# A change to a kernel

A Trainium2 kernel in raw Bass. Each change is traced through the code before it is run; then its result is given, and at the end why.

## The inputs

From the reference program:

~~~python
D_MODEL = 1024
BATCH = 1
SEQ = 256
DEPTH = 1
MOBA_HEADS = 8
MOBA_HEAD_DIM = 64
MOBA_BLOCK = 256
MOBA_TOPK = 3
MOBA_Q_CHUNK = 32
GLA_HEADS = 4
GLA_DK = D_MODEL // 2 // GLA_HEADS
GLA_DV = D_MODEL // GLA_HEADS
GLA_GATE_RANK = 16
GLA_GATE_TAU = 16.0
GLA_CHUNK = 64
T5_BUCKETS = 32
T5_MAX_DIST = 128
D_FF = 4 * D_MODEL
EPS = 1e-6
MOBA_WIDTH = MOBA_HEADS * MOBA_HEAD_DIM
GLA_K_WIDTH = GLA_HEADS * GLA_DK
GLA_V_WIDTH = GLA_HEADS * GLA_DV
IN_SPLIT_SIZES = (MOBA_WIDTH, MOBA_WIDTH, MOBA_WIDTH,
                  GLA_K_WIDTH, GLA_K_WIDTH, GLA_V_WIDTH, GLA_GATE_RANK, GLA_V_WIDTH,
                  D_MODEL, D_MODEL)
IN_SPLIT_POINTS = tuple(sum(IN_SPLIT_SIZES[:i + 1]) for i in range(len(IN_SPLIT_SIZES) - 1))
D_IN = sum(IN_SPLIT_SIZES)
DEPTH_2 = 2
N_EVEN = (DEPTH_2 + 1) // 2
N_ODD = DEPTH_2 // 2
RMS_EPS = 1e-6
LN_EPS = 1e-5
W_A = D_MODEL
CONV_K = 31
A_GROUPS = 8
H_B = 4
DQK_B = D_MODEL // (2 * H_B)
DV_B = D_MODEL // H_B
W_B = H_B * DV_B
def setup_inputs(seed=0):
    out = dict(first_inputs(seed))
    for name, value in second_inputs(seed + 1).items():
        if name != "x":
            out[name + "_2"] = value
    return out
def setup_inputs(seed=0):
    import zlib
    import numpy as np
    out = dict(_drawn_inputs(seed))
    spreads = {}
    factors = {'moba_q_norm_g': 5.94,
     'moba_k_norm_g': 7.471,
     'even_conv_b_2': 3.439,
     'even_gn_b_2': 6.295,
     'even_hn_g_2': 2.911,
     'odd_g_q_2': 8.0,
     'odd_g_kv_2': 4.124}
    for name, (base, spread) in spreads.items():
        noise = np.random.default_rng([zlib.crc32(name.encode()), seed]).standard_normal(out[name].shape)
        drawn = base * np.exp(spread * noise) if base else spread * noise
        out[name] = jnp.asarray(drawn.astype(out[name].dtype))
    for name, factor in factors.items():
        out[name] = (out[name] * factor).astype(out[name].dtype)
    return out
~~~

## The kernel

This version passes the check below. Parts that the changes do not touch are left out, as marked.

~~~python
import math
from contextlib import ExitStack
import concourse.bass as bass
from concourse import mybir
F32 = mybir.dt.float32
F32R = mybir.dt.float32r
I32 = mybir.dt.int32
ALU = mybir.AluOpType
ACT = mybir.ActivationFunctionType
AX = mybir.AxisListType
P = 128
TOK = 256
NT = TOK // P
D = 1024
# ... lines 15 to 34 left out
def program(nc, A, out):
    ctx = ExitStack()
    with ctx:
        def sb(name, shape, dt=F32, c=ctx):
            return c.enter_context(nc.sbuf_tensor(name, shape, dt))
        sems = {}
        def sem(name):
            if name not in sems:
                sems[name] = ctx.enter_context(nc.semaphore(name))
            return sems[name]
        w_in, e_in, o_in = A["w_in"][0], A["even_w_in_2"][0], A["odd_w_in_2"][0]
# ... lines 46 to 65 left out
        for n in range(2):
            chunk(f"bm{n}", A["w_branch_moba"][0], 512 * n, 512, 4, "ym")
            chunk(f"bg{n}", A["w_branch_gla"][0], 512 * n, 512, 8, "yg")
        for part in (range(0, 4), range(4, 8)):
            for n in range(2):
                chunk(f"wo{n}", A["w_out"][0], 512 * n, 512, 8, "mix", part)
        for n in range(8):
            chunk(f"up{n}", A["w_up"][0], 512 * n, 512, 8, "n2")
        for n in range(2):
            chunk(f"dn{n}", A["w_down"][0], 512 * n, 512, 32, "u")
        if STAGES >= 2:
            for name, n0 in [("ea0", 0), ("eg", 7168), ("eb0", 1024), ("ea1", 512), ("eb1", 1536), ("eq", 3072), ("ek", 3584),
# ... lines 78 to 80 left out
            for part in (range(8, 16), range(0, 4), range(4, 8)):
                for n in range(2):
                    chunk(f"ey{n}", A["even_w_out_2"][0], 512 * n, 512, 16, "ey", part)
        if STAGES >= 3:
            ukv, uq = A["odd_w_ukv_2"][0], A["odd_w_uq_2"][0]
# ... lines 86 to 95 left out
            chunk("ofd", A["odd_w_fd_2"][0], 0, 512, 4, "fr")
            for n in range(2):
                chunk(f"oy{n}", A["odd_w_out_2"][0], 512 * n, 512, 12, "oy")
# ... lines 99 to 101 left out
        AUX = [("vec",)] + split_keys("n1", 8) + [("bias",)]
        AUX += [("qkT", w, j) for w in range(2) for j in range(2)]
        AUX += [("glT",), ("qk0", 0), ("qk0", 1)] + [("qk1", p, i) for i in range(2) for p in range(2)]
        AUX += [("gz", 0), ("gz", 1)]
        AUX += [("pt", i) for i in range(6)]
        AUX += [("gqT", 0), ("gqT", 1), ("gkT", 0), ("gkT", 1)]
        AUX += [("pv", 0), ("pv", 1), ("kdt", 0), ("kdt", 1), ("ga", 0), ("ga", 1)]
        AUX += [("kv", j, i) for j in range(3) for i in range(2)]
        AUX += [("o", t, i) for t in range(2) for i in range(2)]
        AUX += split_keys("ym", 4) + split_keys("yg", 8) + split_keys("mix", 8) + split_keys("n2", 8)
        AUX += split_keys("u", 32)
# ... lines 113 to 119 stand in the diff
            AUX += split_keys("eh", 8) + split_keys("ea", 8)
        if STAGES >= 3:
            AUX += split_keys("on", 8) + split_keys("cq", 3) + split_keys("ckv", 2) + [("krT",)]
            AUX += [("dft", g) for g in range(4)] + split_keys("fr", 4) + [("knT", j) for j in range(4)]
            AUX += [("qnT", j) for j in range(4)] + [("qrT", j) for j in range(2)]
            for h in range(8):
                AUX += [("os", h)] + [("opt", h - 1)] * (h >= 1) + [("opv", (h - 3) // 2)] * (h >= 3 and h % 2)
            AUX += [("opt", 7), ("opv", 3)] + split_keys("yd", 4) + split_keys("yc", 8)
        PLACE = {key: i for i, key in enumerate(AUX)}
        SPLITS = {key: i for i, key in enumerate(k for k in AUX if k[0] == "tr")}
        raw = [sb(f"raw{i}", [P, UNIT]) for i in range(RAW)]
# ... lines 131 to 133 left out
        XN = sb("XN", [P, NT, D])
        a_hi, a_lo = sb("a_hi", [P, 8, TOK], F32R), sb("a_lo", [P, 8, TOK], F32R)
        b_hi, b_lo = sb("b_hi", [P, 12, TOK], F32R), sb("b_lo", [P, 12, TOK], F32R)
        ident = sb("ident", [P, P])
# ... lines 138 to 167 left out
        def flat(ap):
            while len(ap.shape) > 2:
                ap = ap.rearrange("p a b -> p (a b)") if len(ap.shape) == 3 else \
                    ap.rearrange("p a b c -> p (a b c)") if len(ap.shape) == 4 else \
                    ap.rearrange("p a b c d -> p (a b c d)")
            return ap
# ... lines 174 to 177 left out
        onehot = flat(GQK[0:33, 0, 0:1])
        ST = [flat(B0[:, :, :]).rearrange("p (h v) -> p h v", h=4),
              flat(B1[:, 0:4]).rearrange("p (h v) -> p h v", h=4),
              flat(B1[:, 4:8]).rearrange("p (h v) -> p h v", h=4)]
        QD = flat(QKN[:, 0]).rearrange("p (h c) -> p h c", h=4)
        KI = flat(QKN[:, 1]).rearrange("p (h c) -> p h c", h=4)
        KD = QKT[:, 0]
        KDT = flat(QKT[:, 1]).rearrange("p (t h d) -> p t h d", t=2, h=4)
        OG = PR[:, 0:2048].rearrange("p (t n) -> p t n", t=2)
        GA = PR[:, 2048:3072].rearrange("p (t h c) -> p t h c", t=2, h=4)
        SGO = flat(PT[:, 0:16]).rearrange("p (t n) -> p t n", t=2)
        YM = GQK[:, 0]
        SG = flat(T[:, :, :, :]).rearrange("p (w t n) -> p w t n", w=2, t=2)
# ... lines 191 to 196 left out
        c3 = ExitStack()
        if STAGES >= 2:
            AV = sb("AV", [P, NT, D], c=c3)
            EQK = sb("EQK", [P, 2, NT, 512], c=c3)
            EQT = sb("EQT", [P, 2, 4, TOK], c=c3)
            EV = sb("EV", [P, NT, 4, 258], c=c3)
            ETMP = sb("ETMP", [P, NT, 512], c=c3)
            WS = sb("WS", [P, 2, D], c=c3)
            SOB = sb("SOB", [P, NT, D], c=c3)
            gng, gnb = sb("gng", [P, D], c=c3), sb("gnb", [P, D], c=c3)
            gates = sb("gates", [P, NT, 2, 2, 4], c=c3)
            gbias = sb("gbias", [P, 16], c=c3)
            rone = sb("rone", [4, 2, TOK], c=c3)
            mcol = sb("mcol", [P, 2, 2, NT, 4], c=c3)
            den = sb("den", [P, 4, 2, NT], c=c3)
# ... lines 212 to 223 stand in the diff
            YTMP = AV
            wcv_in = SOB[0:31, 0]
            FW = SOB[0:31, 1, 0:512].rearrange("p (w c) -> p w c", w=2)
            STEP, PAD = 98, 15
            F_ROWS = ((0, 0, PAD, P - PAD), (0, STEP - PAD, 0, PAD + P - STEP),
                      (1, 0, PAD + P - STEP, STEP - PAD), (1, 2 * STEP - PAD - P, 0, 2 * P - 2 * STEP + PAD))
            I_COLS = ((0, 0, STEP), (STEP, 0, P - STEP), (0, P - STEP, 2 * STEP - P), (2 * STEP - P, 0, TOK - 2 * STEP))
            FROM = (((0, 0),), ((0, 1), (1, 2)), ((1, 3),))
            INTO = (((0, 0), (1, 1)), ((1, 2), (2, 3)))
            def spectrum(b, w):
                return SOB[:, b, 512 * w:512 * w + 512] if b < 2 else junk[:, 512 * w:512 * w + 512]
            BLOCKS = ((0, 0, 0, 0, 256), (0, 1, 256, 128, 128), (1, 0, 0, 0, 128), (1, 1, 128, 0, 256))
            RF, RX = XN[0:4, 0, 0:512].rearrange("p (d t) -> p d t", d=2), XN[0:4, 0, 512:1024].rearrange("p (d t) -> p d t", d=2)
            RG, RM = XN[0:4, 1, 0:512].rearrange("p (d t) -> p d t", d=2), XN[0:4, 1, 512:1024].rearrange("p (d t) -> p d t", d=2)
        c3.close()
# ... lines 239 to 269 left out
        def bank(key):
            return aux[PLACE[key] % 4]
        def aux_wait(e, key):
            i = PLACE[key]
            e.wait_ge(sem(f"aux_ready{i % 4}"), i // 4 + 1)
        def aux_free(ins, key):
            ins.then_inc(sem(f"aux_free{PLACE[key] % 4}"), 1)
        def aux_done(e, key):
            i = PLACE[key]
            e.wait_ge(sem(f"aux_free{i % 4}"), i // 4 + 1)
# ... lines 280 to 327 left out
        def halves(key):
            return bank(key)[:, :].rearrange("p (k t) -> p k t", k=2)
        block = ctx.enter_context(nc.Block())
        @block.sync
        def _(sp):
            for n in range(2):
                cs = slice(512 * n, 512 * n + 512)
                sp.dma_start(H[:, :, cs], A["x"][0].rearrange("(t p) d -> p t d", p=P)[:, :, cs]
# ... lines 336 to 349 left out
        def _(pool):
            chain = Chain(pool, "pool_chain")
            pool.memset(vec_in[:, :], 0.0).then_inc(sem("vec_zero"), 1)
            chain(pool.memset(ident[:, :], 0.0))
            pool.affine_select(out=ident[:, :], in_=ident[:, :], compare_op=ALU.not_equal, fill=1.0, base=0,
                               pattern=[[-1, P]], channel_multiplier=1).then_inc(sem("ident"), 1)
            pool.wait_ge(sem("vec_zero"), 1)
            chain(pool.memset(t5x[:, :], NEG))
            pool.dma_start(t5x[0:32, :], A["t5_bias"]).then_inc(sem("t5_in"), 16)
            pool.dma_start(onehot, A["onehot"]).then_inc(sem("t5_in"), 16)
            pool.dma_start(gup[:, :], A["gla_gate_up"][0]).then_inc(sem("gup_in"), 16)
            for name, key in VEC_LOADS[1::2]:
                r, n = VEC_ROWS[name]
                pool.dma_start(vec_in[r:r + n, :], A[key][0].rearrange("(r c) -> r c", c=P)).then_inc(sem("vec_in_pool"), 16)
            aux_done(pool, ("bias",))
            pool.dma_start(A["skew"][:, 0], bias_rows).then_inc(sem("bias_out"), 16)
            pool.wait_ge(sem("bias_out"), 16)
            one = bass.AP(tensor=A["skew"].tensor, offset=A["skew"].offset, ap=[[512 * P, 8], [0, P - 1], [1, 384]])
            pool.dma_start(A["skew"][:, 1:P, 0:384], one).then_inc(sem("skew_out"), 16)
            pool.wait_ge(sem("skew_out"), 16)
            for a in range(2):
                src = bass.AP(tensor=A["skew"].tensor, offset=A["skew"].offset + 512 * P * a + P - 1,
                              ap=[[511, P], [1024 * P, 4], [1, TOK]])
                pool.dma_start(B1[:, 4 * a:4 * a + 4], src).then_inc(sem("bias_in"), 16)
            for t in range(NT):
                aux_done(pool, ("ga", t))
                chain(pool.affine_select(out=GA[:, t], in_=GA[:, t], compare_op=ALU.is_ge, fill=0.0, base=0,
                                         pattern=[[0, 4], [1, P]], channel_multiplier=-1))
                pool.memset(GA[0:64, t, :, 64:128], 0.0).then_inc(sem("ga_masked"), 1)
# ... lines 379 to 385 stand in the diff
                    pool.dma_start(FW[:, :, P * a:P * a + P], rows[0:31, :, 0:P]).then_inc(sem("wcv_in"), 16)
                for j, (_, p0, r0, n) in enumerate(F_ROWS):
# ... lines 388 to 401 stand in the diff
                        v = DW[:, h, d].rearrange("p (b c) -> p b c", b=3)[:, 0:3:2]
# ... lines 403 to 408 stand in the diff
                pool.wait_ge(sem("h_out"), 2 * NT)
                pool.dma_start(pos_i[:, :], A["positions_2"][0].rearrange("(t p) -> p t", p=P),
                               allow_slow_non_contiguous=True).then_inc(sem("pos_in"), 16)
                pool.dma_start(invf[:, :], A["inv_freq"].partition_broadcast(P)).then_inc(sem("pos_in"), 16)
                pool.dma_start(dft_s[:, :], A["dft_s"].rearrange("(t p) n -> p t n", p=P)).then_inc(sem("dft_in"), 16)
                pool.dma_start(dft_c[:, :], A["dft_c"].rearrange("a p n -> p a n")).then_inc(sem("dft_in"), 16)
                pool.dma_start(post2[:, :], A["odd_g_post_2"][0].partition_broadcast(P)).then_inc(sem("post_in"), 16)
        @block.scalar
        def _(act):
            chain = Chain(act, "act_chain")
            at = [0]
# ... lines 420 to 424 left out
            def pump(c, ahead=SPLIT - 1):
                last = min(CH[CI[c]]["units"][-1] + ahead, len(UN) - 1)
                while at[0] <= last:
                    u = at[0]
                    act.wait_ge(sem(f"raw_in{u % RAW}"), 16 * (u // RAW + 1))
                    if u >= SPLIT:
                        act.wait_ge(sem("units_used"), u - SPLIT + 1)
                    act.activation(w_view(whi[u % SPLIT], u), w_view(raw[u % RAW], u), ACT.Copy
                                   ).then_inc(sem("hi_done"), 1)
                    at[0] += 1
            def split_hi(name, ks, g=None):
                for j in range(ks[0] // 2, (ks[-1] + 2) // 2):
                    key = ("tr", name, j)
                    aux_wait(act, key)
                    for i in range(min(2, ks[-1] + 1 - 2 * j)):
                        hi = act_tile(name, 2 * j + i)[0]
                        if g is None:
                            ins = act.activation(hi, halves(key)[:, i], ACT.Copy)
                        else:
                            ins = act.activation(hi, halves(key)[:, i], ACT.Copy, scale=g(2 * j + i))
                    ins.then_inc(sem("hi_split"), 1)
            def rstd(ap, n, eps=0):
                use("natural_log_exp_and_others")
                chain(act.activation(ap, ap, ACT.Ln, scale=1.0 / n, bias=epsc[0:ap.shape[0], eps:eps + 1]))
                return act.activation(ap, ap, ACT.Exp, scale=-0.5)
# ... lines 450 to 458 left out
            def copy_out(c, dst, t, func=ACT.Copy, scale=1.0):
# ... lines 460 to 462 left out
                acc_free(act.activation(dst, acc_of(c, t), func, scale=scale), c)
            act.wait_ge(sem("vec_zero"), 1)
            for name, key in VEC_LOADS[0::2]:
                r, n = VEC_ROWS[name]
                act.dma_start(vec_in[r:r + n, :], A[key][0].rearrange("(r c) -> r c", c=P)).then_inc(sem("vec_in"), 16)
            for name, key in (("mq", "moba_q_norm_g"), ("mk", "moba_k_norm_g")):
                r = VEC_ROWS[name][0]
                for i in range(2):
                    act.dma_start(vec_in[r:r + 1, 64 * i:64 * i + 64], A[key]).then_inc(sem("vec_in"), 16)
# ... lines 472 to 474 left out
            aux_done(act, ("vec",))
# ... lines 476 to 480 left out
            for w, c in enumerate(("mq", "mk")):
                pump(c)
                for t in range(NT):
                    acc_wait(act, c, t)
                    act.activation(QKN[:, w, t], acc_of(c, t), ACT.Square, scale=rms(0, t)).then_inc(sem("q_square"), 1)
                act.wait_ge(sem("q_sum"), 2 * w + 2)
                rstd(flat(qst[:, w]), 64).then_inc(sem("q_rstd"), 1)
# ... lines 488 to 496 left out
            aux_wait(act, ("glT",))
# ... lines 498 to 509 left out
            for j in range(2):
                aux_wait(act, ("gz", j))
# ... lines 512 to 522 left out
            act.activation(T4, T3, ACT.Exp, scale=-1.0 / 16).then_inc(sem("g_exp"), 1)
            act.wait_ge(sem("g_rest"), 1)
            act.activation(T2, T2, ACT.Exp, scale=1.0 / 16).then_inc(sem("g_exp"), 1)
# ... lines 526 to 528 left out
            for i in range(6):
                aux_wait(act, ("pt", i))
# ... lines 531 to 534 left out
            for t in range(NT):
                aux_wait(act, ("kdt", t))
                aux_free(act.activation(flat(KDT[:, t]), bank(("kdt", t))[:, :], ACT.Copy), ("kdt", t))
            for t in range(NT):
                aux_wait(act, ("ga", t))
# ... lines 540 to 544 left out
            for t in range(NT):
                for i in range(2):
                    aux_wait(act, ("o", t, i))
# ... lines 548 to 554 left out
            rstd(flat(gst[:, :]), 256).then_inc(sem("g_rstd"), 1)
# ... lines 556 to 579 left out
            for n in range(9):
                if n < 8:
                    pump(f"up{n}")
                    for t in range(NT):
                        copy_out(f"up{n}", RL[:, n % 2, t], t, ACT.Relu, rms(1, t))
# ... lines 585 to 588 left out
            if STAGES >= 2:
# ... lines 590 to 614 left out
                for t in range(NT):
                    copy_out("ea0", AV[:, t, 0:512], t, scale=rms(2, t))
                pump("eb0")
                use("natural_log_exp_and_others")
                aux_wait(act, ("gat", 1))
                chain(act.activation(flat(RX), bank(("gat", 1))[0:4, :], ACT.Abs))
                chain(act.activation(flat(RX), flat(RX), ACT.Exp, scale=-1.0))
                act.activation(flat(RX), flat(RX), ACT.Ln, bias=epsc[0:4, 2:3]).then_inc(sem("eg_ln"), 1)
                for t in range(NT):
                    copy_out("eb0", ETMP[:, t], t, ACT.Sigmoid, rms(2, t))
                for n in range(2):
                    key = ("ws", 0, n)
                    aux_wait(act, key)
                    aux_free(act.activation(WS[:, 0, 512 * n:512 * n + 512], bank(key)[:, :], ACT.Copy, scale=64.0), key)
                for n in range(2):
                    key = ("ws", 1, n)
                    aux_wait(act, key)
# ... lines 632 to 642 stand in the diff
                    copy_out("eb1", ETMP[:, t], t, ACT.Sigmoid, rms(2, t))
# ... lines 644 to 660 stand in the diff
                def turned_heads(w):
                    for j in range(2):
                        aux_wait(act, ("eqT", w, j))
                        aux_free(act.activation(EQT[:, w, 2 * j:2 * j + 2], halves(("eqT", w, j)), ACT.Copy,
                                                scale=(1.0, 128.0 ** -0.5)[w]), ("eqT", w, j))
                def group_rstd(i):
                    act.wait_ge(sem("bn_done"), i + 1)
                    rstd(bag[:, 8 * i:8 * i + 8, 1], 1, eps=1).then_inc(sem("bn_rstd"), 1)
                def conv_silu(i):
                    use("silu_and_others")
                    for t in range(NT):
# ... lines 672 to 674 left out
                def numerators(h):
                    act.wait_ge(sem("den"), h + 1)
                    for t in range(NT):
                        aux_free(act.activation(HM[:, t, 256 * h:256 * h + 256], bank(("num", h, 0, t))[:, 0:256],
                                                ACT.Copy, scale=den[:, h, 0, t:t + 1]), ("num", h, 0, t))
# ... lines 680 to 693 left out
                for t in range(NT):
                    copy_out("ev0", EV[:, t, 0:2, 0:256], t, scale=rms(2, t))
# ... lines 696 to 698 left out
                for t in range(NT):
                    copy_out("ev1", EV[:, t, 2:4, 0:256], t, scale=rms(2, t))
# ... lines 701 to 705 left out
                for t in range(NT):
                    aux_done(act, ("num", 3, 1, t))
# ... lines 708 to 712 left out
                rstd(flat(est[:, :]), 256).then_inc(sem("h_rstd"), 1)
# ... lines 714 to 726 left out
            if STAGES >= 3:
# ... lines 728 to 730 left out
                for w, (c, n) in enumerate((("oq", 384), ("okv", 256))):
                    pump(c)
                    for t in range(NT):
                        acc_wait(act, c, t)
                        act.activation(junk[:, 512 * t:512 * t + n], acc_of(c, t)[:, 0:n], ACT.Square, scale=rms(3, t),
                                       accum_out=cst[:, w, t:t + 1])
                        if w == 1:
                            act.activation(KR0[:, t], acc_of(c, t)[:, 256:320], ACT.Copy, scale=rms(3, t))
                        ins = act.activation(XN[:, t, 384 * w:384 * w + n], acc_of(c, t)[:, 0:n], ACT.Copy,
                                             scale=rms(3, t))
# ... lines 741 to 759 left out
                def keys(n):
                    pump(f"oc{n}")
                    for t in range(NT):
                        acc_wait(act, f"oc{n}", t)
                        act.activation(KN[:, t, 2 * n:2 * n + 2],
                                       acc_of(f"oc{n}", t).rearrange("p (h w d) -> p h w d", h=2, w=2)[:, :, 0],
                                       ACT.Copy, scale=cst[:, 1, t:t + 1]).then_inc(sem("kn_copied"), 1)
                gate("oz0", lambda t: SZC[:, t, 0:512])
                for g in range(4):
                    aux_wait(act, ("dft", g))
# ... lines 770 to 781 left out
                for j in range(4):
                    aux_wait(act, ("qnT", j))
                    aux_free(act.activation(QNT[:, 2 * j:2 * j + 2], halves(("qnT", j)), ACT.Copy, scale=192.0 ** -0.5),
                             ("qnT", j))
                for j in range(2):
                    aux_wait(act, ("qrT", j))
# ... lines 788 to 791 left out
                def exponentials(h):
                    aux_wait(act, ("os", h))
# ... lines 794 to 798 left out
                def turned(h):
                    aux_wait(act, ("opt", h))
# ... lines 801 to 810 left out
        def _(dve):
            chain = Chain(dve, "dve_chain")
            at = [0]
            def pump(c, ahead=SPLIT - 1, between=None):
                last = min(CH[CI[c]]["units"][-1] + ahead, len(UN) - 1)
                while at[0] <= last:
                    u = at[0]
                    at[0] += 1
                    if u not in BY_POOL:
                        lo_part(dve, u).then_inc(sem("lo_done"), 1)
                        if between:
                            between()
            def split_lo(name, ks, g=None):
                for j in range(ks[0] // 2, (ks[-1] + 2) // 2):
                    key = ("tr", name, j)
                    aux_wait(dve, key)
# ... lines 827 to 846 left out
            aux_wait(dve, ("vec",))
# ... lines 848 to 852 left out
            aux_wait(dve, ("bias",))
# ... lines 854 to 869 left out
            for w in range(2):
                for j in range(2):
                    key = ("qkT", w, j)
                    aux_wait(dve, key)
# ... lines 874 to 877 left out
            for p in range(2):
                key = ("qk0", p)
                aux_wait(dve, key)
# ... lines 881 to 885 left out
            for i in range(2):
                for p in range(2):
                    key = ("qk1", p, i)
                    hs = slice(4 * p + 2 * i, 4 * p + 2 * i + 2)
                    aux_wait(dve, key)
# ... lines 891 to 906 left out
            dve.tensor_tensor_scan(flat(T3), rmask[:, :], flat(T2), 0.0, ALU.mult, ALU.add).then_inc(sem("g_cum"), 1)
# ... lines 908 to 913 left out
            dve.reciprocal(flat(pst[:, 2]), flat(pst[:, 1])).then_inc(sem("p_recip"), 1)
            dve.wait_ge(sem("g_exp"), 1)
            chain(dve.tensor_copy(edl[:, :, :], T1.rearrange("p h (j e) -> p h j e", e=64)[:, :, :, 63]))
            for j in range(2):
                hs = slice(2 * j, 2 * j + 2)
                aux_wait(dve, ("gqT", j))
# ... lines 920 to 922 left out
            for j in range(2):
                hs = slice(2 * j, 2 * j + 2)
                aux_wait(dve, ("gkT", j))
# ... lines 926 to 931 left out
            for t in range(NT):
                aux_wait(dve, ("pv", t))
# ... lines 934 to 938 left out
            for j in range(3):
                for i in range(2):
                    key = ("kv", j, i)
                    aux_wait(dve, key)
# ... lines 943 to 967 left out
            for n in range(2):
                cs = slice(512 * n, 512 * n + 512)
                pump(f"bm{n}")
                for t in range(NT):
                    acc_done(dve, f"gm{n}", t)
                    acc_wait(dve, f"bm{n}", t)
                    acc_free(dve.tensor_tensor(MX[:, t, cs], acc_of(f"bm{n}", t), SG[:, 0, t, cs], ALU.mult), f"bm{n}")
# ... lines 975 to 977 left out
                for t in range(NT):
                    acc_done(dve, f"gg{n}", t)
                    acc_wait(dve, f"bg{n}", t)
                    acc_free(dve.tensor_tensor(MTMP, acc_of(f"bg{n}", t), SG[:, 1, t, cs], ALU.mult), f"bg{n}")
                    acc_done(dve, f"bg{n}", t)
                    acc_done(dve, f"bm{n}", t)
                    ins = dve.tensor_tensor(MX[:, t, cs], MX[:, t, cs], MTMP, ALU.add)
# ... lines 985 to 1011 left out
            if STAGES >= 2:
# ... lines 1013 to 1021 left out
                for t in range(NT):
                    acc_wait(dve, "eg", t)
                    for d in range(2):
                        ins = dve.scalar_tensor_tensor(out=gates[:, t, :, d],
# ... lines 1026 to 1028 left out
                                                       op0=ALU.mult, op1=ALU.add)
# ... lines 1030 to 1032 left out
                ins = dve.tensor_scalar(flat(RF), bank(("gat", 1))[0:4, :], 0.0, None, ALU.min)
                aux_free(ins, ("gat", 1))
                aux_done(dve, ("gat", 1))
                chain(dve.tensor_tensor(flat(RF), flat(RF), flat(RX), ALU.subtract))
                dve.tensor_tensor_scan(RX[:, 0], rone[:, 0], RF[:, 0], 0.0, ALU.mult, ALU.add)
                chain(dve.tensor_tensor_scan(RX[:, 1, ::-1], rone[:, 0], RF[:, 1, ::-1], 0.0, ALU.mult, ALU.add))
                aux_wait(dve, ("gat", 0))
                aux_free(dve.tensor_tensor(flat(RG), bank(("gat", 0))[0:4, :], flat(RX), ALU.subtract), ("gat", 0))
                aux_done(dve, ("gat", 0))
                dve.tensor_tensor_scan(RM[:, 0], RG[:, 0], rone[:, 1], 0.0, ALU.max, ALU.add)
                chain(dve.tensor_tensor_scan(RM[:, 1, ::-1], RG[:, 1, ::-1], rone[:, 1], 0.0, ALU.max, ALU.add))
                dve.tensor_tensor(flat(RF), flat(RX), flat(RM), ALU.add).then_inc(sem("m_rows"), 1)
                def gate_values(n):
                    cs = slice(512 * n, 512 * n + 512)
                    for t in range(NT):
                        acc_done(dve, f"ea{n}", t)
# ... lines 1049 to 1062 stand in the diff
                    for t in range(NT):
                        key = ("cvT", n, t)
                        aux_wait(dve, key)
                        aux_free(dve.tensor_tensor(AV[:, t, cs], bank(key)[:, :], cvb[:, cs], ALU.add), key)
                def group_stats(i):
                    for t in range(NT):
                        aux_done(dve, ("cvT", i, t))
                        for g in range(4):
                            ins = dve.bn_stats(bst[:, 8 * i + 4 * t + g], AV[:, t, P * (4 * i + g):P * (4 * i + g + 1)])
                    chain(ins)
                    for g in range(8):
                        ins = dve.bn_aggr(bag[:, 8 * i + g], bst[:, 8 * i + g])
                    ins.then_inc(sem("bn_done"), 1)
                def group_norm(i):
                    dve.wait_ge(sem("gn_in"), 32)
                    dve.wait_ge(sem("bn_rstd"), i + 1)
                    cs = slice(512 * i, 512 * i + 512)
# ... lines 1080 to 1084 left out
                    for t in range(NT):
                        ins = dve.tensor_tensor(AV[:, t, cs], AV[:, t, cs], gng[:, cs], ALU.mult)
                    chain(ins)
                    for t in range(NT):
                        dve.tensor_tensor(AV[:, t, cs], AV[:, t, cs], gnb[:, cs], ALU.add).then_inc(sem("gn_out"), 1)
                def conv_out(i):
                    cs = slice(512 * i, 512 * i + 512)
                    for t in range(NT):
                        acc_done(dve, f"ez{i}", t)
                        dve.wait_ge(sem("gn_silu"), 2 * i + t + 1)
                        dve.tensor_tensor(AV[:, t, cs], XN[:, t, cs], SZA[:, t, cs], ALU.mult
                                          ).then_inc(sem("ya_ready"), 1)
                def denominators(h):
                    banks = [(d, t) for d in range(2) for t in range(NT)]
                    for d, t in banks:
                        aux_wait(dve, ("num", h, d, t))
                        ins = dve.tensor_tensor(den[:, h, d, t:t + 1], bank(("num", h, d, t))[:, 256:257],
                                                mcol[:, 1, d, t, h:h + 1], ALU.max)
                    chain(ins)
                    for d, t in banks:
                        one = den[:, h, d, t:t + 1]
                        ins = dve.scalar_tensor_tensor(out=one, in0=bank(("num", h, d, t))[:, 256:257], scalar=-1.0,
# ... lines 1107 to 1110 left out
                    for t in range(NT):
                        dve.wait_ge(sem("den"), h + 1)
                        aux_done(dve, ("num", h, 0, t))
                        hs = HM[:, t, 256 * h:256 * h + 256]
                        aux_free(dve.scalar_tensor_tensor(out=hs, in0=bank(("num", h, 1, t))[:, 0:256],
                                                          scalar=den[:, h, 1, t:t + 1], in1=hs,
                                                          op0=ALU.mult, op1=ALU.add), ("num", h, 1, t))
                def gate_product(n):
                    cs = slice(512 * n, 512 * n + 512)
                    for t in range(NT):
                        acc_done(dve, f"eo{n}", t)
                        acc_done(dve, f"ew{n}", t)
                        ins = dve.tensor_tensor(SOB[:, t, cs], SOB[:, t, cs], ETMP[:, t], ALU.mult)
                        ins.then_inc(sem("etmp_used"), 1)
                def heads_gated(n):
                    dve.wait_ge(sem("h_rstd"), 1)
                    dve.wait_ge(sem("etmp_used"), 2 * n + 2)
                    for t in range(NT):
                        for h in (2 * n, 2 * n + 1):
                            hs = slice(256 * h, 256 * h + 256)
                            ins = dve.scalar_tensor_tensor(out=HM[:, t, hs], in0=HM[:, t, hs], scalar=est[:, t, h:h + 1],
                                                           in1=SOB[:, t, hs], op0=ALU.mult, op1=ALU.mult)
# ... lines 1133 to 1138 stand in the diff
                aux_wait(dve, ("mcol",))
                dve.tensor_scalar(flat(mcol[:, 0]), bank(("mcol",))[:, 0:16], -1.0, None, ALU.mult)
                aux_free(dve.tensor_copy(flat(mcol[:, 1]), bank(("mcol",))[:, 16:32]), ("mcol",))
# ... lines 1142 to 1150 stand in the diff
                group_norm(0)
                pump("ev0", 3)
                group_stats(1)
                pump("ev1", 2)
                for h in range(4):
                    key = ("kq", h)
                    aux_wait(dve, key)
                    dve.wait_ge(sem("dw_masked"), 2 * h + 2)
                    for d, st, o, a, n in BLOCKS:
                        ins = dve.tensor_tensor(DW[:, h, d, o:o + n], DW[:, h, d, o:o + n],
                                                halves(key)[:, st, a:a + n], ALU.mult)
                    aux_free(ins, key)
# ... lines 1163 to 1184 left out
                def times_gain(c, n, i, g, tmp):
                    if n == 0:
                        dve.wait_ge(sem("post_in"), 16 * (i + 1))
                    for t in range(NT):
                        dve.wait_ge(sem("y_squared"), 4 * i + 2 * n + t + 1)
                        cs = slice(512 * n, 512 * n + 512)
                        acc_free(dve.tensor_tensor(tmp[:, t, cs], acc_of(f"{c}{n}", t), g[:, cs], ALU.mult), f"{c}{n}")
                def add_normed(c, i, tmp):
                    dve.wait_ge(sem("y_rstd"), i + 1)
                    for n in range(2):
                        cs = slice(512 * n, 512 * n + 512)
                        for t in range(NT):
                            acc_done(dve, f"{c}{n}", t)
                            dve.scalar_tensor_tensor(out=H[:, t, cs], in0=tmp[:, t, cs], scalar=yrms[:, i, t:t + 1],
                                                     in1=H[:, t, cs], op0=ALU.mult, op1=ALU.add
# ... lines 1200 to 1204 left out
            if STAGES >= 3:
# ... lines 1206 to 1215 left out
                for w in range(2):
                    k, a = flat(turns[:, w]), flat(ang[:, :])
                    chain(dve.tensor_scalar(k, a, 1.0 / (2 * math.pi), 0.25 * w, ALU.mult, ALU.add))
                    chain(dve.tensor_scalar(k, k, magic, magic, ALU.add, ALU.subtract))
                    u = flat(trig[:, w])
                    chain(dve.scalar_tensor_tensor(out=u, in0=k, scalar=-C1, in1=a, op0=ALU.mult, op1=ALU.add))
                    chain(dve.scalar_tensor_tensor(out=u, in0=k, scalar=-C2, in1=u, op0=ALU.mult, op1=ALU.add))
                    chain(dve.scalar_tensor_tensor(out=u, in0=k, scalar=-C3, in1=u, op0=ALU.mult, op1=ALU.add))
                    chain(dve.tensor_scalar(k, u, 0.5 * math.pi * w, 3.1415925, ALU.add, ALU.min))
# ... lines 1225 to 1256 left out
                def key_tiles(j):
                    aux_wait(dve, ("knT", j))
                    aux_free(dve.tensor_copy(KNT[:, 2 * j:2 * j + 2], halves(("knT", j))), ("knT", j))
                pump("oz0")
                aux_wait(dve, ("krT",))
# ... lines 1262 to 1289 left out
                def heads_out(p):
                    key = ("opv", p)
                    aux_wait(dve, key)
# ... lines 1293 to 1299 left out
                for h in range(8):
                    aux_wait(dve, ("os", h))
                    dve.tensor_reduce(omx[:, h], halves(("os", h)), AX.X, ALU.max, negate=True).then_inc(sem("o_max"), 1)
# ... lines 1303 to 1317 left out
        def _(pe):
# ... lines 1319 to 1348 left out
            def take(key):
                assert AUX[order[0]] == key, (AUX[order[0]], key)
                i = order[0]
                order[0] += 1
                if i >= 4:
                    pe.wait_ge(sem(f"aux_free{i % 4}"), i // 4)
                return aux[i % 4]
            def give(ins, key):
                ins.then_inc(sem(f"aux_ready{PLACE[key] % 4}"), 1)
# ... lines 1358 to 1367 left out
            pe.wait_ge(sem("ident"), 1)
# ... lines 1369 to 1405 left out
            def logits(out_ap, p, hp, t, ns):
                rows = slice(64 * p, 64 * p + 64)
# ... lines 1408 to 1480 left out
            for j in range(3):
                rows = slice(64 * (j % 2), 64 * (j % 2) + 64)
# ... lines 1483 to 1492 left out
            for t in range(NT):
                pe.wait_ge(sem("ga_masked"), t + 1)
                for i in range(2):
                    b = take(("o", t, i))
                    for h in (2 * i, 2 * i + 1):
                        cs = slice(TOK * (h % 2), TOK * (h % 2) + TOK)
                        ins = pe.matmul(b[:, cs], GA[:, t, h], GV[:, t, 256 * h:256 * h + 256], start=True, stop=False,
                                        skip_group_check=True)
                        for j in (2 * t, 2 * t + 1):
# ... lines 1502 to 1504 left out
                            ins = pe.matmul(b[r0:r0 + 64, cs], QD[:, h, 64 * j:64 * j + 64], ST[j - 1][:, h],
                                            start=False, stop=True, skip_group_check=True)
                    give(ins, ("o", t, i))
            product("gm0")
            for t in range(NT):
                aux_done(pe, ("pv", t))
# ... lines 1511 to 1551 left out
            if STAGES >= 2:
# ... lines 1553 to 1560 left out
                for k in range(2):
                    b = take(("gat", k))
                    for d in range(2):
                        for t in range(NT):
                            ins = pe.transpose(b[0:4, TOK * d + P * t:TOK * d + P * t + P], gates[:, t, k, d], ident[:, :])
                    give(ins, ("gat", k))
                pe.wait_ge(sem("wcv_in"), 48)
                for w in range(2):
                    for n in range(2):
                        b = take(("ws", w, n))
                        give(pe.matmul(b[:, :], FW[:, w, 1::2],
                                       wcv_in[:, 512 * n:512 * n + 512], start=True, stop=True), ("ws", w, n))
                product("ea1")
                def transformed(n):
                    pe.wait_ge(sem("u_gated"), 2 * n + 2)
                    for i in range(3):
                        b = take(("fx", n, i))
                        for t, j in FROM[i]:
                            ins = pe.matmul(b[:, :], FT[:, j, 1::2], AV[:, t, 512 * n:512 * n + 512],
# ... lines 1580 to 1598 stand in the diff
                for g, R in enumerate((RG, RF)):
                    for d in range(2):
                        for t in range(NT):
# ... lines 1602 to 1611 stand in the diff
                def turn_heads(w, c):
                    for t in range(NT):
                        acc_done(pe, c, t)
                    for j in range(2):
                        b = take(("eqT", w, j))
                        for i in range(2):
                            for t in range(NT):
                                k = 2 * j + i
                                ins = pe.transpose(b[:, TOK * i + P * t:TOK * i + P * t + P],
                                                   EQK[:, w, t, P * k:P * k + P], ident[:, :])
                        give(ins, ("eqT", w, j))
                turn_heads(0, "eq")
# ... lines 1624 to 1627 left out
                for w in range(2):
                    for j in range(2):
                        aux_done(pe, ("eqT", w, j))
                for h in range(4):
                    b = take(("kq", h))
                    for st in range(NT):
                        ins = pe.matmul(b[:, TOK * st:TOK * st + TOK], EQT[:, 1, h, P * st:P * st + P], EQT[:, 0, h],
                                        start=True, stop=True)
                    give(ins, ("kq", h))
                product("ev1", 2, 4)
                pe.wait_ge(sem("even_consts"), 1)
                def numerators(h):
                    for t in range(NT):
                        acc_done(pe, f"ev{h // 2}", t)
                    aux_done(pe, ("kq", h))
                    for d in range(2):
                        for t in range(NT):
                            b = take(("num", h, d, t))
                            src = {(0, 0): [(0, 0)], (0, 1): [(1, 0), (2, 1)], (1, 0): [(0, 0), (1, 1)],
                                   (1, 1): [(2, 1)]}[d, t]
                            for i, (blk, st) in enumerate(src):
                                ins = pe.matmul(b[:, 0:257], DW[:, h, d, P * blk:P * blk + P], EV[:, st, h, 0:257],
                                                start=i == 0, stop=i == len(src) - 1)
                            give(ins, ("num", h, d, t))
# ... lines 1652 to 1671 left out
            if STAGES >= 3:
                def turn_pairs(key, src):
                    b = take(key)
                    for i in range(2):
                        for t in range(NT):
                            ins = pe.transpose(b[:, TOK * i + P * t:TOK * i + P * t + P], src(i, t), ident[:, :])
                    give(ins, key)
# ... lines 1679 to 1759 left out
                for h in range(8):
                    b = take(("os", h))
                    rows = slice(64 * (h % 2), 64 * (h % 2) + 64)
# ... lines 1763 to 1803 left out
def kernel(**inputs):
# ... lines 1805 to 1810 left out
    A = {name: nc.dram_tensor("in_" + name, a.shape, mybir.dt.from_np(a.dtype), kind="ExternalInput").ap()
         for name, a in arrays.items()}
    A["skew"] = nc.dram_tensor("skew", (8, P, 512), F32, kind="Internal").ap()
# ... lines 1814 to 1817 left out
~~~

## The check

Each version is built for the chip and then run in the instruction-level simulator with its race detector on. The run must end, and the outputs must be finite and agree with the reference within bounds. A version can fail by a data race, a semaphore race, a deadlock, NaN or inf, wrong values, a read of memory that it has not written, or a refusal by the build. The simulator fills memory that was never written with NaN and refuses most reads of bytes that still belong to an earlier tile. The race detector takes semaphore waits and drains, with what follows from them, as order. Queue order serves between TensorE's matmuls and transposes, except in the row-tile case below; on another engine it does not order a compute instruction's write after an earlier compute instruction's read, whatever the distance. It also counts as data races, when nothing orders them, two engines on one PSUM bank and 32-partition quadrant, reads included; two matmuls from different row tiles of one tiling mode into one bank and quadrant; and two Pool instructions in which different Q7 cores both read or both write the same 16 partitions, the cores being counted from each operand's start partition. A wait on an engine's compute instruction covers its earlier compute instructions. Most reads of SBUF or PSUM bytes last written under another tensor's name are refused, padding included.

## Change 1, to the kernel above

~~~diff
--- before.py
+++ after.py
@@ -113,7 +113,7 @@
         if STAGES >= 2:
             AUX += split_keys("en", 8) + [("gat", 0), ("gat", 1)] + [("ws", w, n) for w in range(2) for n in range(2)]
             AUX += [("fx", 0, b) for b in range(3)] + [("cvT", 0, t) for t in range(NT)] + [("mcol",)]
-            AUX += [("mb", h) for h in range(4)] + [("fx", 1, b) for b in range(3)]
+            AUX += [("fx", 1, b) for b in range(3)]
             AUX += [("eqT", 0, j) for j in range(2)] + [("cvT", 1, t) for t in range(NT)] + [("eqT", 1, j) for j in range(2)]
             AUX += [("kq", h) for h in range(4)]
             AUX += [("num", h, d, t) for h in range(4) for d in range(2) for t in range(2)]
@@ -212,12 +212,13 @@
             est = sb("est", [P, NT, 4], c=c3)
             bst, bag = sb("bst", [P, 16, 6], c=c3), sb("bag", [P, 16, 2], c=c3)
             FT = sb("FT", [P, 4, 2 * P], c=c3)
-            FI = sb("FI", [P, 2, 4, P], c=c3)
+            FI = sb("FI", [P, 4, P], c=c3)
             cvb = sb("cvb", [P, D], c=c3)
             c3w = ExitStack()
             DW = sb("DW", [P, 4, 2, 384], c=c3w)
             c3w.close()
             e_hi, e_lo = sb("e_hi", [P, 4, TOK], F32R, c=c3), sb("e_lo", [P, 4, TOK], F32R, c=c3)
+            MB = flat(EQT[:, :, :, :]).rearrange("p (h d t) -> p h d t", h=4, d=2)
             HM = flat(EQK[:, :, :, :]).rearrange("p (t n) -> p t n", t=NT)
             SZA = flat(EQT[:, :, :, :]).rearrange("p (t n) -> p t n", t=NT)
             post_g = flat(EV[:, 0])[:, 0:D]
@@ -379,7 +380,7 @@
             if STAGES >= 2:
                 pool.wait_ge(sem("units_used"), CH[CI["dn0"]]["units"][0] + 1)
                 chain(pool.memset(FT[:, :, :], 0.0))
-                chain(pool.memset(FI[:, :, :, :], 0.0))
+                chain(pool.memset(FI[:, :, :], 0.0))
                 pool.dma_start(wcv_in, A["even_conv_w_2"][0]).then_inc(sem("wcv_in"), 16)
                 rows = A["dft_s"].rearrange("n (a c) -> n a c", a=2)
                 for a in range(2):
@@ -388,14 +389,25 @@
                     pool.dma_start(FT[p0:p0 + n, j].rearrange("p (a c) -> p a c", a=2), rows[r0:r0 + n, :, 0:P]).then_inc(sem("ft_in"), 16)
                 odd = A["dft_s"].rearrange("(f two) (a c) -> f two a c", two=2, a=2)
                 for j, (p0, m0, n) in enumerate(I_COLS):
-                    for w in range(2):
-                        for a in range(2):
-                            pool.dma_start(FI[64 * a:64 * a + 64, w, j, p0:p0 + n], odd[0:64, 1, (a + w) % 2, m0:m0 + n]
-                                           ).then_inc(sem("fi_in"), 16)
+                    for a in range(2):
+                        pool.dma_start(FI[64 * a:64 * a + 64, j, p0:p0 + n], odd[0:64, 1, a, m0:m0 + n]
+                                       ).then_inc(sem("fi_in"), 16)
                 pool.dma_start(gbias[:, :], A["even_b_gate_2"][0].partition_broadcast(P)).then_inc(sem("gbias_in"), 16)
                 pool.dma_start(cvb[:, :], A["even_conv_b_2"][0].partition_broadcast(P)).then_inc(sem("cvb_in"), 16)
                 pool.dma_start(gng[:, :], A["even_gn_g_2"][0].partition_broadcast(P)).then_inc(sem("gn_in"), 16)
                 pool.dma_start(gnb[:, :], A["even_gn_b_2"][0].partition_broadcast(P)).then_inc(sem("gn_in"), 16)
+                def swap_halves(n):
+                    for b in range(3):
+                        aux_done(pool, ("fx", n, b))
+                        for a in range(2):
+                            own, other = slice(64 * a, 64 * a + 64), slice(64 - 64 * a, 128 - 64 * a)
+                            pool.dma_start(spectrum(b, 1)[other], spectrum(b, 0)[own]).then_inc(sem(f"swapped{b}"), 16)
+                swap_halves(0)
+                pool.wait_ge(sem("m_rows"), 1)
+                pool.dma_start(A["skew"][0, 0:4], flat(RM)).then_inc(sem("rm_out"), 16)
+                pool.wait_ge(sem("rm_out"), 16)
+                rows = bass.AP(tensor=A["skew"].tensor, offset=A["skew"].offset, ap=[[0, P], [512, 4], [1, 512]])
+                pool.dma_start(MB.rearrange("p h d t -> p h (d t)"), rows).then_inc(sem("mb_in"), 16)
                 for h in range(4):
                     pool.wait_ge(sem("dw_exp"), h + 1)
                     for d in range(2):
@@ -403,6 +415,7 @@
                         pool.affine_select(out=v, in_=v, compare_op=ALU.is_ge, fill=0.0, base=0,
                                            pattern=[[0, 2], [1 - 2 * d, P]], channel_multiplier=2 * d - 1
                                            ).then_inc(sem("dw_masked"), 1)
+                swap_halves(1)
                 aux_wait(pool, ("num", 3, 1, 1))
                 pool.dma_start(post_g, A["even_g_post_2"][0].partition_broadcast(P)).then_inc(sem("post_in"), 16)
             if STAGES >= 3:
@@ -632,11 +645,20 @@
                     for a in range(2):
                         rows = slice(64 * a, 64 * a + 64)
                         ins = act.activation(WS[rows, 1, 512 * n:512 * n + 512], bank(key)[rows, :], ACT.Copy,
-                                             scale=(-64.0, 64.0)[a])
+                                             scale=(64.0, -64.0)[a])
                     aux_free(ins, key)
                 pump("ea1")
                 for t in range(NT):
                     copy_out("ea1", AV[:, t, 512:1024], t, scale=rms(2, t))
+                def spectra_out(n):
+                    if n == 1:
+                        aux_done(act, ("cvT", 0, 0))
+                        aux_done(act, ("cvT", 0, 1))
+                    for b in range(3):
+                        key = ("fx", n, b)
+                        aux_wait(act, key)
+                        aux_free(act.activation(spectrum(b, 0), bank(key)[:, :], ACT.Copy), key)
+                spectra_out(0)
                 pump("eb1")
                 for t in range(NT):
                     act.wait_ge(sem("u_gated"), t + 1)
@@ -644,17 +666,17 @@
                 aux_done(act, ("mcol",))
                 use("natural_log_exp_and_others")
                 act.activation(flat(mcol[:, 1]), flat(mcol[:, 1]), ACT.Exp, scale=-1.0).then_inc(sem("clamp"), 1)
+                act.wait_ge(sem("mb_in"), 16)
                 for h in range(4):
-                    aux_wait(act, ("mb", h))
                     for d, st, o, a, n in BLOCKS:
-                        ins = act.activation(DW[:, h, d, o:o + n], halves(("mb", h))[:, d, a:a + n], ACT.Relu,
+                        ins = act.activation(DW[:, h, d, o:o + n], MB[:, h, d, a:a + n], ACT.Relu,
                                              bias=mcol[:, 0, d, st, h:h + 1])
-                    aux_free(ins, ("mb", h))
-                    aux_done(act, ("mb", h))
+                    chain(ins)
                     act.activation(flat(DW[:, h]), flat(DW[:, h]), ACT.Exp, scale=-1.0).then_inc(sem("dw_exp"), 1)
                 pump("eq")
                 for t in range(NT):
                     copy_out("eq", EQK[:, 0, t], t, scale=rms(2, t))
+                spectra_out(1)
                 pump("ek")
                 for t in range(NT):
                     copy_out("ek", EQK[:, 1, t], t, scale=rms(2, t))
@@ -1049,14 +1071,17 @@
                         acc_done(dve, f"eb{n}", t)
                         dve.tensor_tensor(AV[:, t, cs], AV[:, t, cs], ETMP[:, t], ALU.mult).then_inc(sem("u_gated"), 1)
                 def filtered(n):
+                    cs = slice(512 * n, 512 * n + 512)
                     for w in range(2):
                         aux_done(dve, ("ws", w, n))
                     for b in range(3):
-                        key = ("fx", n, b)
-                        aux_wait(dve, key)
+                        dve.wait_ge(sem(f"swapped{b}"), 32 * (n + 1))
                         for w in range(2):
-                            ins = dve.tensor_tensor(spectrum(b, w), bank(key)[:, :], WS[:, w, 512 * n:512 * n + 512], ALU.mult)
-                        aux_free(ins, key)
+                            ins = dve.tensor_tensor(spectrum(b, w), spectrum(b, w), WS[:, w, cs], ALU.mult)
+                    chain(ins)
+                    for b in range(3):
+                        dve.tensor_tensor(spectrum(b, 0), spectrum(b, 0), spectrum(b, 1), ALU.add
+                                          ).then_inc(sem("filtered"), 1)
                 def conv_rows(n):
                     dve.wait_ge(sem("cvb_in"), 16)
                     cs = slice(512 * n, 512 * n + 512)
@@ -1133,6 +1158,7 @@
                     ins.then_inc(sem("yh_ready"), 1)
                 gate_values(0)
                 pump("ea1")
+                pump("eb1", 1)
                 filtered(0)
                 pump("eb1", 3)
                 conv_rows(0)
@@ -1142,9 +1168,8 @@
                 pump("eb1")
                 gate_values(1)
                 group_stats(0)
-                pump("eq", 3)
+                pump("eq")
                 filtered(1)
-                pump("eq")
                 pump("ek", 3)
                 conv_rows(1)
                 pump("ek")
@@ -1580,19 +1605,16 @@
                                             start=j != 2, stop=j != 1)
                         give(ins, ("fx", n, i))
                 def convolved(n):
-                    for i in range(3):
-                        aux_done(pe, ("fx", n, i))
+                    pe.wait_ge(sem("filtered"), 3 * n + 3)
                     for t in range(NT):
                         b = take(("cvT", n, t))
                         for i, j in INTO[t]:
-                            for w in range(2):
-                                ins = pe.matmul(b[:, :], FI[:, w, j], spectrum(i, w), start=(j % 2, w) == (0, 0),
-                                                stop=(j % 2, w) == (1, 1))
+                            ins = pe.matmul(b[:, :], FI[:, j], spectrum(i, 0), start=j % 2 == 0, stop=j % 2 == 1)
                         give(ins, ("cvT", n, t))
                 pe.wait_ge(sem("ft_in"), 64)
                 transformed(0)
                 product("eb1")
-                pe.wait_ge(sem("fi_in"), 256)
+                pe.wait_ge(sem("fi_in"), 128)
                 convolved(0)
                 pe.wait_ge(sem("m_rows"), 1)
                 b = take(("mcol",))
@@ -1602,10 +1624,6 @@
                             o = 4 * (4 * g + 2 * d + t)
                             ins = pe.transpose(b[:, o:o + 4], R[:, d, P * t:P * t + P], ident[0:4, 0:4])
                 give(ins, ("mcol",))
-                for h in range(4):
-                    b = take(("mb", h))
-                    give(pe.matmul(b[:, :], ident[0:4, h:h + 1].to_broadcast([4, P]), flat(RM), start=True, stop=True),
-                         ("mb", h))
                 product("eq")
                 transformed(1)
                 product("ek")
~~~

### Trace

1. Diff in order.
   - AUX: four ("mb", h) keys go.
   - FI shrinks from [P,2,4,P] to [P,4,P]. MB becomes a view of EQT.
   - Pool: smaller FI memset, 8 FI loads, `swap_halves` on `swapped0..2`, and RM sent through `skew` into MB (`rm_out`, `mb_in`). `swap_halves(1)` follows the masks.
   - ACT: signs of WS[:,1] flip, `spectra_out` drains the fx banks, and the relu reads MB with a `chain`.
   - DVE: `filtered` works in SBUF, adds the two parts and increments `filtered`. The pump order changes.
   - PE: `convolved` uses one matmul per pair, `fi_in` is awaited at 128, and the mb matmuls go.

2. Bank rotation. With fx(0,0) at place a: fx a..a+2, cvT(0,·) a+3 and a+4, mcol a+5, fx(1,·) a+6..a+8. PE takes fx0, cvT0, mcol, fx1 in that order, matching the list. Four keys were removed, so later keys keep their bank modulo 4. fx(1,0) reuses the bank of fx(0,2), freed by ACT. The next two reuse those of cvT(0,0) and cvT(0,1), freed by `conv_rows(0)`. Each key has one free: fx from ACT alone, the DVE one being removed.

3. Is the algebra kept? Old FI[64a+f, w] held odd row f of half (a+w)%2, so old FI[:,1] is FI[:,0] with halves exchanged. The old second term is therefore FI0[q] times X[swap q] times WS1[swap q]. FW is loaded twice, at P*a for a=0,1, from `rows[0:31, :, 0:P]`, and `1::2` gives 64 equal columns per half, so the ws bank has equal halves. WS1[swap q] only changes sign: (-64,64) becomes (64,-64), as written. `own` 0:64 goes to 64:128, and 64:128 to 0:64. The products match the old sum.

4. Matmul flags. INTO[0] has j=0 (start) then j=1 (stop); INTO[1] has j=2 (start) then j=3 (stop). `j % 2 == 0` and `j % 2 == 1` give exactly that. FI loads: 4 columns × 2 halves × 16 = 128.

5. Does ACT overwrite SOB too soon in trip n=0? wcv_in and FW lie in SOB and are read by PE's ws matmuls. `aux_wait(act, ("fx", 0, b))` waits for a PE matmul issued after them, which covers them. junk is also written (b=2): the fx matmuls waited on `u_gated` 2, so earlier DVE work is covered, and ACT's earlier writes reach the same point through the copies `gate_values(0)` waits for. The left-out junk uses show nothing further.

6. Swap DMAs. Pool waits for the ACT free of fx(n,b), then two DMAs each add 16. DVE waits for 32*(n+1). The Trainium skill (DMA page) warns that two DMAs sharing a semaphore can pass an intermediate count; here 32 is the full total of both. Could trip 1 fill trip 0's wait? Trip 1's DMAs need `spectra_out(1)`, which waits for cvT(0,0) and cvT(0,1) to be freed; those need PE after `filtered` 3, hence after DVE passed 32. No mix is possible.

7. DVE in `filtered(0)`: the b loop multiplies spectrum(b,0) in place only after both DMAs that read it have ended. `chain(ins)` after the sixth product covers the earlier five, then three adds increment `filtered` to 3. PE waits 3, and 6 for n=1. In trip 1, ACT overwrites spectrum(b,0) after cvT(0,·) was freed, so PE's reads are over; the DMA into spectrum(b,1) follows the old adds by the same path.

8. RM through DRAM. `m_rows` follows the chained RM scans. The write fills skew[0,0:4] with 4×512 elements, `rm_out` 16 is awaited, and then the AP [[0,P],[512,4],[1,512]] reads rows at stride 512, row h of RM with d*256+t, which is what `MB[:, h, d, a:a + n]` takes. Do the old `bias_in` DMAs still read skew? Pool has no wait of its own, but stage 1 must consume B1 before ST overlays it, and `m_rows` comes after stage 1's result H; the waiting line itself is left out. Later writers of XN such as `conv_silu` sit on ACT behind `mb_in`.

9. MB in EQT. 4·2·256 = 2048 elements, the size of 2·4·256, under the same tensor name. It is loaded after `m_rows`, when stage 1 is over. Next writer: `turned_heads(0)` on ACT. Queue order would not cover the relu reads, but `chain(ins)` for each h, h=3 included, awaits them. That chain also replaces the removed `aux_done` between relu and exp.

10. FI frees 2 KiB, so cvb, DW and e_hi move down. cvb lands in the old upper half of FI, which Pool already memset at the same moment after the same `units_used` wait. DW lands on the old FI end or cvb, and is written far later. Nothing grows.

11. Deadlock, first half. ACT: ea1 copies, `spectra_out(0)`, pump eb1. PE: ea1, fx0, eb1, cvT0. DVE: gate 0, pump ea1, pump eb1 to last+1, `filtered(0)`. DVE's new pump needs hi parts that ACT makes after `spectra_out(0)`, which needs only PE's fx0 and not DVE's filter. PE's eb1 does not need the filter. Pool reaches `swap_halves(0)` after loads only.

12. Second half. DVE reaches `gate_values(1)` before pump eq, so `u_gated` 4 comes. Pump eq needs at most the last-but-one unit of eq used, and PE runs eq before `transformed(1)`. ACT runs the dw_exp loop (needs mb_in, and mcol from DVE), pump eq, then fx1. Pool needs dw_exp 1..4, then fx1 frees, then swaps; DVE waits 64. dw_exp needs nothing from `filtered(1)`. The graph has no cycle.

13. Legality: tensor_tensor on SBUF fp32 operands with equal start partitions; the DMAs touch SBUF and DRAM only, with partitions in dim 0.

14. The riskiest new access is ACT's reuse of spectrum(b,0) in trip 1 while PE or the swaps might still read; `aux_done(act, ("cvT", 0, 1))` closes it. EQT reuse is closed by `chain(ins)`. No fault was met, so the forecast is a pass, with residual doubt about left-out lines.

Verdict before the run: it passes the check (chance of passing: 86 in 100).

### Result

The version passed the check. It also gave the right result on a Trainium2 chip.

## Why change 1 passed

A near version deadlocked:

~~~text
DeadlockException: Deadlock detected!
simulate(): machine quiescent with 21 timeline(s) still parked — deadlock:
  core 0 I-1532: parked on SemWait { wait: SyncWait { sync_type: semaphore, id: 135, ant_name: Some("mb_in"), wait_mode: sem_ge_imm, wait_value: Some(16), wait_reg: None }, receive_overhead_ns: 8 }
  core 0 I-2986: parked on SemWait { wait: SyncWait { sync_type: semaphore, id: 148, ant_name: Some("hi_done"), wait_mode: sem_ge_imm, wait_value: Some(159), wait_reg: None }, receive_overhead_ns: 7 }
[cut]
~~~

From that version to this one:

~~~diff
--- before.py
+++ after.py
@@ -404,5 +404,4 @@
                             pool.dma_start(spectrum(b, 1)[other], spectrum(b, 0)[own]).then_inc(sem(f"swapped{b}"), 16)
                 swap_halves(0)
-                swap_halves(1)
                 pool.wait_ge(sem("m_rows"), 1)
                 pool.dma_start(A["skew"][0, 0:4], flat(RM)).then_inc(sem("rm_out"), 16)
@@ -417,4 +416,5 @@
                                            pattern=[[0, 2], [1 - 2 * d, P]], channel_multiplier=2 * d - 1
                                            ).then_inc(sem("dw_masked"), 1)
+                swap_halves(1)
                 aux_wait(pool, ("num", 3, 1, 1))
                 pool.dma_start(post_g, A["even_g_post_2"][0].partition_broadcast(P)).then_inc(sem("post_in"), 16)
~~~

The change could most easily have broken in the order of Pool's queue. ACT waits `act.wait_ge(sem("mb_in"), 16)` before its relu loop, `pump("eq")` and `spectra_out(1)`. Pool's `swap_halves(1)` starts with `aux_done(pool, ("fx", n, b))`, which only the copies in `spectra_out(1)` satisfy. Pool must therefore issue the RM round trip and the MB load before that wait. Here it does: `swap_halves(0)`, `m_rows`, `rm_out`, the load that raises `mb_in`, the `dw_exp` loop, then `swap_halves(1)`. That loop needs only ACT's exp after `mb_in`, so everything runs forward.

The near version has `swap_halves(1)` directly after `swap_halves(0)`. Pool then waits for the fx(1,·) frees, ACT waits for `mb_in`, and the load that raises it stands behind Pool's wait. The message shows the ACT half, I-1532 parked on `mb_in` at 16. I-2986, parked on `hi_done` at 159, is likely a consumer of the hi parts that ACT's blocked `pump("eq")` would make. PE's fx(1,·) matmuls come after `product("eq")`. The deciding rule comes from the code: each engine's stream stops at its first unmet wait.

The trace in hindsight. The forecast was right. Step 12 decided it: Pool takes "dw_exp 1..4, then fx1 frees", with `mb_in` raised before both. Two side remarks are false. Step 11, "Pool reaches `swap_halves(0)` after loads only": Pool also passes the `units_used` wait for dn0 and the two ga masks. Step 10, "cvb lands in the old upper half of FI": cvb is 4 KiB and that half 2 KiB, so with consecutive allocation the rest falls on cvb's own old bytes. Neither changes the outcome. Steps 5, 8, 11 and 12 leaned on left-out lines (junk, stage 1's wait on `bias_in`, `lo_part`, `product`). The passing run settles the doubt about deadlock and the detector's view of the skew reuse; the chip run gave the right result too.

To carry over. When a change puts several handoffs with another engine on one in-order queue, list that queue's waits and the other engine's waits side by side, and check that no wait stands before the instruction that the other engine needs in order to satisfy it.
